# Two-layer adaptively modulated trunk with token mixing and routed experts

A Trainium2 kernel in Tile, and a series of changes to it. Each change is traced through the code, then its result is given.

The kernel keeps the activations of 256 tokens by 1,024 channels in `xT` and runs two layers on them, each with a modulated norm, two token mixers, a merge and sixteen routed experts. The modulation vector `mod` has 48 columns per layer: the prologue computes the first sixteen for layer 0, and `ada_piece` computes the others from streamed weights before the experts start. Expert weights come as chunks that `fetch` places round-robin over the ring pools in `slots`. Seven units of experts pass through `hidden`, `turn`, `down` and `scatter`, and `rest` serves tokens above the capacities inside conditional blocks. Pools open and close on exit stacks, and dependencies between tiles order the engines and the DMA queues.

## The kernel

This version passes the check below. Parts that the changes do not touch are left out, as marked.

~~~python
import itertools
import math
from contextlib import ExitStack, contextmanager
import numpy as np
import concourse.bass as bass
import concourse.tile as tile
from concourse import mybir
from concourse._compat import with_exitstack
F32 = mybir.dt.float32
F32R = mybir.dt.float32r
I32 = mybir.dt.int32
AF = mybir.ActivationFunctionType
ALU = mybir.AluOpType
AX = mybir.AxisListType
T = 256
D = 1024
L = 2
NK = D // 128
NE = 16
FIRST = (4, 5, 12, 13)
CAPS = (32,) * 5 + (64,) * 6 + (96,)
UNITS = (((0, 32), (1, 32), (2, 32), (3, 32)), ((11, 96), (4, 32)), ((5, 64), (6, 64)), ((7, 64), (8, 64)), ((9, 64), (10, 64)))
LATER = 0
PW = (1, 2, 4, 12)
STEPS = "x0 p0 x1 p1 a i0 a i1 k c0 a b x2 p2 h0 i2 a c1 x3 h1 p3 i3 a q0 z c2 c3 q1 m4 r"
K = dict(mlo=0, olo=0, at='a', pt='a', ss='v', ch=0, kp='v', bon='p', al='v', ysq='p', ya='p', yc='v', tha='p', ar='p', m='v', rsq='a', rope='p', ps=(2, 2, 2, 1, 1), mab=(0, 0, 0))
MS, MP, MQ = K["mab"]
XB = 4
SQV = 0
DUM = 0
RA_N, RB_N, RC_N, RE_N = 3, 5, 7, 2
NEG = -1e30
TINY = float(np.finfo(np.float32).tiny)
DEC = 0.5 * math.exp(-0.5)
GELU_C = math.sqrt(2.0 / math.pi)
MAGIC = float(0x5F3759DF)
V_ADA, V_NG, V_BIN, V_MU, V_W0, V_A0, V_KK, V_KA, V_RK, V_GNG, V_GNB, V_BM, V_C = (
    0, 48, 64, 78, 92, 96, 100, 104, 108, 112, 116, 120, 136)
NV = 144
C_ID, C_TRI, C_IO, C_LOW, C_KEY = 0, 128, 256, 512, 528
NC = 544
C_B64, C_SM, C_AM, C_CM, C_B8, C_LM, C_BM, C_DJ, C_RM, C_COS, C_SIN, C_CC, C_CS, C_RI, C_ST = (
    0, 128, 384, 640, 768, 896, 1088, 1096, 1104, 1360, 1376, 1392, 1400, 1408, 1410)
NR_ = 1442
R_B, R_G = 0, 1304
NR = 1304 + 256
M_WA, M_G2, M_C2, M_CP, M_WG = 0, 512, 1024, 1280, 1312
NM = 1312 + 192
def _rope(pos):
    inv = np.power(np.float32(500000.0), -np.arange(8, dtype=np.float32) * np.float32(2.0) / np.float32(16))
    ang = pos.astype(np.float32)[:, None] * inv[None, :].astype(np.float32)
    return np.cos(ang).astype(np.float32), np.sin(ang).astype(np.float32)
def _constants():
# ... lines 54 to 85 left out
    c[:32, C_CC:C_CC + 8] = np.tile(co, (2, 1))
    c[:32, C_CS:C_CS + 8] = np.tile(si, (2, 1))
    c[:, C_ST:C_ST + 32] = (p % 32)[:, None] == np.arange(32)[None, :]
    c[:, C_RI] = p >= 31
    c[:, C_RI + 1] = 1.0
    return np.concatenate([m_, c], axis=1)
@with_exitstack
def tile_trunk(ctx: ExitStack, tc: tile.TileContext, a: dict, layers=L, dump=None):
    nc = tc.nc
    ve, ac, po, pe, sp = nc.vector, nc.scalar, nc.gpsimd, nc.tensor, nc.sync
    dump = dump or (lambda *x: None)
    cst = ctx.enter_context(tc.tile_pool(name="cst", bufs=1))
    ringa = ctx.enter_context(tc.tile_pool(name="ringa", bufs=RA_N, reuse_waits="tile"))
    ringd = ctx.enter_context(tc.tile_pool(name="ringd", bufs=1, reuse_waits="tile"))
    lay = ctx.enter_context(tc.tile_pool(name="lay", bufs=1))
    tn = ctx.enter_context(tc.tile_pool(name="tn", bufs=2))
    phase = {}
    def psum_phase(name, **bufs):
        if phase:
            phase["stack"].close()
        phase["stack"] = ExitStack()
        phase["pool"] = phase["stack"].enter_context(
            tc.tile_pool(name="ps" + name, bufs=2, space=bass.MemoryType.PSUM, reuse_waits="tile"))
        phase["bufs"] = bufs
    def ps(tag):
        return phase["pool"].tile([128, 512], F32, name="ps_" + tag, tag=tag, bufs=phase["bufs"][tag])
    C = cst.tile([128, NC], F32, name="C")
    ac.dma_start(C[:, 0:128], a["cst"][:, 0:128])
    ident = C[:, C_ID:C_ID + 128]
    ones = cst.tile([128, 128], F32, name="ones")
    ve.memset(ones, 1.0)
    mhalf = cst.tile([128, 1], F32, name="mhalf")
    ve.memset(mhalf, -0.5)
    xT = cst.tile([128, NK, T], F32, name="xT")
    rw = cst.tile([128, NK * NE + NE], F32, name="rw")
    @contextmanager
    def later(n):
        tc.cur_priority += n
        yield
        tc.cur_priority -= n
    def load(name, *idx, pool=None):
        w = (pool or ringa).tile([128, 2048], F32, name="w", tag="w")
        src = a[name]
        for i in idx:
            src = src[i]
        sp.dma_start(w, src)
        return w
    def rsqrt_n(x, n, pool, parts=128):
        it = pool.tile([128, n], I32, name="rs_i", tag=f"rs_i{n}", bufs=2)[:parts]
        h = pool.tile([128, n], F32, name="rs_h", tag=f"rs_h{n}", bufs=2)[:parts]
        t = pool.tile([128, n], F32, name="rs_t", tag=f"rs_t{n}", bufs=2)[:parts]
# ... lines 137 to 140 left out
        for i in range(3):
            ve.tensor_mul(t, y, y)
            ve.tensor_mul(t, t, h)
            y2 = pool.tile([128, n], F32, name="rs_y", tag=f"rs_y{n}_{i % 2}", bufs=2)[:parts]
# ... lines 145 to 147 left out
    def rsqrt(x, n, pool, parts=128):
        if n not in PW:
            return rsqrt_n(x, n, pool, parts)
        y = pool.tile([128, n], F32, name="rs", tag=f"rs{n}")[:parts]
        persist["pow"] = po.tensor_tensor(y, x, mhalf[:parts].to_broadcast([parts, n]), op=ALU.pow)
        return y
    ENG = {"p": po, "v": ve, "a": ac}
    def cp(e, out, x):
        if e == "a":
            ac.activation(out, x, AF.Copy)
        else:
            ENG[e].tensor_copy(out, x)
    def sqr(e, out, x):
        if e == "a":
            ac.activation(out, x, AF.Square)
        else:
            ENG[e].tensor_mul(out, x, x)
    def bc(ap, shape):
        return ap.to_broadcast(shape)
    def load_vec(l):
        v = lay.tile([128, NV], F32, name="vec", tag="vec", bufs=2)
        ac.dma_start(v, a["vec"][l])
        return v
    def ada_begin(v):
        cs = lay.tile([128, NK], F32, name="cs", tag="cs")
        ac.activation(cs, v[:, V_C:V_C + 8], AF.Tanh, scale=0.5)
        ve.tensor_scalar(cs, cs, 0.5, 0.5, op0=ALU.mult, op1=ALU.add)
        ve.tensor_mul(cs, cs, v[:, V_C:V_C + 8])
        return cs
    def ada_piece(l, ci, mod, v, crow):
        for r in range(2):
            w = load("ada", l, ci, r, pool=ringd).rearrange("p (j k) -> p j k", j=2)
            for j in range(2):
                o = 4 * ci + 2 * r + j
                ve.tensor_tensor_reduce(w[:, j, :], w[:, j, :], crow, 1.0, 0.0, op0=ALU.mult, op1=ALU.add,
                                        accum_out=mod[:, o:o + 1])
        ve.tensor_add(mod[:, ci * 4:ci * 4 + 4], mod[:, ci * 4:ci * 4 + 4], v[:, V_ADA + ci * 4:V_ADA + ci * 4 + 4])
    def sumsq(p, d, sq):
        ac.activation(sq, xT[:, d, :], AF.Square)
        for tt in range(2):
            pe.matmul(p[:, tt:tt + 1], lhsT=sq[:, tt * 128:tt * 128 + 128], rhs=ones[:, 0:1],
                      start=(d == 0 and tt == 0), stop=(d == NK - 1), skip_group_check=True)
    def norm_rs(p):
        ms = tn.tile([128, 2], F32, name="ms", tag="ms")
        ve.tensor_scalar(ms, p[:, 0:2], 1.0 / D, 1e-6, op0=ALU.mult, op1=ALU.add)
        return rsqrt(ms, 2, tn)
    def norm_gain(v, which, mod, sc0):
        G = tn.tile([128, NK], F32, name="ng", tag="ng")
        ve.scalar_tensor_tensor(G, mod[:, sc0:sc0 + 8], 1.0, v[:, V_NG + 8 * which:V_NG + 8 * which + 8],
                                op0=ALU.add, op1=ALU.mult)
        return G
    def rs_rows(rs):
        pr = ps("tr")
        for tt in range(2):
            pe.matmul(pr[:, tt * 128:tt * 128 + 128], lhsT=rs[:, tt:tt + 1].to_broadcast([128, 128]), rhs=ident,
                      start=True, stop=True)
        return pr
    def norm_apply(h2, pr, G, mod, sh0, room):
        for k in range(NK):
            t = room[k // 4][:, k % 4]
            sh = mod[:, sh0 + k:sh0 + k + 1]
            ve.scalar_tensor_tensor(t, xT[:, k, :], G[:, k:k + 1], pr[:, 0:T], op0=ALU.mult, op1=ALU.mult)
            ac.activation(h2[0][:, k, :], t, AF.Identity, bias=sh)
            ve.scalar_tensor_tensor(h2[1][:, k, :], t, sh, h2[0][:, k, :].bitcast(F32), op0=ALU.add, op1=ALU.subtract)
    def split(hi, lo, x, e=ve):
        ac.activation(hi, x, AF.Copy)
        e.tensor_sub(lo, x, hi.bitcast(F32))
    def split_w(pool, w, e=ve):
        wh, wl = [pool.tile([128, NK, 128], F32R, name=f"w2{i}", tag=f"w2{i}") for i in range(2)]
        split(wh, wl, w, e)
        return wh, wl
    def mm3(out, w2, x2, ks=range(NK)):
        for j in range(2):
            for k in ks:
                for i in range(2 - j):
                    pe.matmul(out, lhsT=w2[i][:, k, :], rhs=x2[j][:, k, :], start=(k == ks[0] and not (i or j)),
                              stop=(k == ks[-1] and j == 1), skip_group_check=True)
    persist = {}
    psum_phase("A0", **dict(zip(("mm", "tr", "rw", "sq", "rc"), K["ps"])))
    v = load_vec(0)
    sp.dma_start(xT, a["x"])
    cs = ada_begin(v)
    pss = ps("sq")
    for k in range(NK):
        sq = tn.tile([128, T], F32, name="nt1", tag="nt1")
        sumsq(pss, k, sq)
    persist["pr"] = rs_rows(norm_rs(pss))
    mod = lay.tile([128, 48], F32, name="mod", tag="mod", bufs=2)
    with tc.tile_pool(name="start", bufs=8, reuse_waits="tile") as start:
        csx = start.tile([128, NK, 32], F32, name="csx", tag="csx", bufs=1)
        ve.tensor_copy(csx, bc(cs.unsqueeze(2), [128, NK, 32]))
        part = start.tile([128, 1], F32, name="part", tag="part", bufs=1)
        ve.memset(part, 1.0 / 32)
        for ci in range(4):
            p = ps("mm")
            for r in range(2):
                w = load("ada0", ci, r, pool=start)
                for j in range(4):
                    pe.matmul(p[32 * j:32 * j + 32, :], lhsT=csx[:, 4 * r + j], rhs=w[:, 512 * j:512 * j + 512],
                              start=(r == 0), stop=(r == 1), skip_group_check=True)
            rows_ = start.tile([128, 512], F32, name="adar", tag="adar", bufs=2)
            ac.activation(rows_, p, AF.Copy)
            p = ps("tr")
            for j in range(4):
                pe.matmul(p[:, j:j + 1], lhsT=rows_[:, 128 * j:128 * j + 128], rhs=part, start=True, stop=True)
            ve.tensor_add(mod[:, ci * 4:ci * 4 + 4], p[:, 0:4], v[:, V_ADA + ci * 4:V_ADA + ci * 4 + 4])
    persist["mod"], persist["vec"] = mod, v
    ve.tensor_copy(C[0:1, 128:129], mod[0:1, 0:1])
    sp.dma_start(C[:, 128:], a["cst"][:, 128:NC])
    for l in range(layers):
        mod, v = persist["mod"], persist["vec"]
        persist["pow0"] = persist["pow"]
        todo = [(l, ci, mod, v) for ci in range(4, 12)]
        if l + 1 < layers:
            mod2, v2 = lay.tile([128, 48], F32, name="mod", tag="mod", bufs=2), load_vec(l + 1)
            persist["mod"], persist["vec"] = mod2, v2
            todo += [(l + 1, ci, mod2, v2) for ci in range(4)]
        def pair(name, pool):
            return [pool.tile([128, NK, T], F32R, name=f"{name}{i}", tag=f"{name}{i}") for i in range(2)]
        h2 = pair("h2", lay)
        P = ExitStack()
        wk = P.enter_context(tc.tile_pool(name=f"wk{l}", bufs=1, reuse_waits="tile"))
        wsp = P.enter_context(tc.tile_pool(name=f"wsp{l}", bufs=2, reuse_waits="tile"))
        def parts(k, n):
            return [wsp.tile([128, 1024], F32R, name=f"w2{i}", tag=f"w2{i}")[:, 0:k * n].rearrange("p (k n) -> p k n", k=k)
                    for i in range(2)]
        R = lay.tile([128, NR_], F32, name="R", tag="R")
        if l == 0:
            ve.tensor_copy(R[0:1, 0:1], mod[0:1, 4:5])
            sp.dma_start(R, a["cst"][:, NC:])
        row = wk.tile([128, NR], F32, name="row")
        mis = wk.tile([128, NM], F32, name="mis")
# ... lines 280 to 284 left out
        hv = wk.tile([128, 8], F32, name="hv")
        ve.tensor_scalar(hv, v[:, V_W0:V_W0 + 8], 0.5, None, op0=ALU.mult)
        hka = wk.tile([128, 8], F32, name="hka")
        ve.tensor_scalar(hka[:, 0:4], v[:, V_KA:V_KA + 4], 0.5, None, op0=ALU.mult)
        ve.tensor_scalar(hka[:, 4:8], v[:, V_KA:V_KA + 4], -0.5, 1.0, op0=ALU.mult, op1=ALU.add)
        omu = wk.tile([128, 28], F32, name="omu")
        ve.tensor_scalar(omu[:, 0:14], v[:, V_MU:V_MU + 14], -1.0, 1.0, op0=ALU.mult, op1=ALU.add)
        ve.tensor_mul(omu[:, 14:28], omu[:, 0:14], v[:, V_BIN:V_BIN + 14])
        hbm = wk.tile([128, 16], F32, name="hbm")
        ve.tensor_scalar(hbm, v[:, V_BM:V_BM + 16], 0.5, None, op0=ALU.mult)
        yaT = wk.tile([128, 4, T], F32, name="yaT")
        win = persist.pop("win", {})
        def wcol(ci, l=l, win=win):
            if ci not in win:
                win[ci] = load("win", l, ci).rearrange("p (k n) -> p k n", k=4 if 8 <= ci < 12 else NK)
            return win[ci]
        NA = ExitStack()
        nka = NA.enter_context(tc.tile_pool(name=f"nka{l}", bufs=1, reuse_waits="tile", side="right"))
        RP = ExitStack()
        rk3 = RP.enter_context(tc.tile_pool(name=f"ri{l}", bufs=1, reuse_waits="tile", side="right"))
        rk2 = RP.enter_context(tc.tile_pool(name=f"rk{l}", bufs=1, reuse_waits="tile", side="right"))
        RQ = ExitStack()
        rk1 = RQ.enter_context(tc.tile_pool(name=f"rp{l}", bufs=1, reuse_waits="tile"))
        def rt(shape, name, bufs=1, dt=F32):
            return (rk3 if name in ("Xs", "TT", "Tm", "Al") else rk2).tile([128] + shape, dt, name=name, tag=name, bufs=bufs)
        def rp(shape, name, bufs=1, dt=F32):
            return rk1.tile([128] + shape, dt, name=name, tag=name, bufs=bufs)
# ... lines 312 to 330 left out
        crow = lay.tile([128, D], F32, name="crow", tag="crow")
# ... lines 332 to 338 left out
        TL = rp([T], "TL")
# ... lines 340 to 358 left out
        def channels(p):
            cols = [((2 + 3 * p + i) // 2, 128 * ((2 + 3 * p + i) % 2)) for i in range(3)]
            xr, xk, xv = rp([T], "xr", XB), rp([T], "xk", XB), rp([T], "xv", XB)
            proj(cols[0], p, xr)
            proj(cols[1], 4 + p, xk)
            proj(cols[2], 8 + p, xv)
            xs[p] = xr, xk, xv
        def prep(p):
# ... lines 367 to 381 left out
            GP = rt([4, 65], "GP", 2)
# ... lines 383 to 412 left out
            BK = rp([4, 128], "BK", 1)
# ... lines 414 to 416 left out
            AR, AT, RB = ARs[p % 2], ATs[p % 2], RBs[p % 2]
# ... lines 418 to 433 left out
            SC = rt([4, 256], "SC", 2)
# ... lines 435 to 447 left out
            UV = rt([4, 128], "UV", 2)
# ... lines 449 to 458 left out
        def inverse(p, AR, AT, RB, SC, UV, bkt, GP, gT, bon):
            heads = [slice(64 * h, 64 * h + 64) for h in range(2)]
            def products(p, x, y):
                for c in range(4):
                    for s in heads:
                        pe.matmul(p[s, c * 64:c * 64 + 64], lhsT=x[s, c, :], rhs=y(s, c), start=True, stop=True,
                                  skip_group_check=True)
                return p[:, 0:256].rearrange("p (c n) -> p c n", c=4)
            def turned(x):
                p = products(ps("rw"), x, lambda s, c: ident[s, s])
                y = rt([4, 64], "Tm", 2)
                ac.activation(y, p, AF.Copy)
                return y
# ... lines 472 to 481 left out
            AB = rt([8, 4, 8], "AB", 1)
            ac.activation(AB.rearrange("p s c t -> p (s c t)"), pab[:, 0:256], AF.Copy)
            X = rt([4, 8], "X", 2)
# ... lines 485 to 489 left out
            TT = rt([4, 64], "TT", 2)
# ... lines 491 to 493 left out
            for li in range(3):
# ... lines 495 to 502 left out
                TT = TTn
# ... lines 504 to 506 left out
        def chain(p, TTd, AR, AT, RB, SC, UV, bkt, GP, gT, bon):
            S = None
            pRY, pUS = ps("sq"), ps("rc")
            pR, pY = pRY[:, 0:256], pRY[:, 256:512]
            for c in range(4):
# ... lines 512 to 553 left out
                if c < 3:
                    S = Sn
# ... lines 556 to 563 left out
            var = rt([4], "var")
            ve.tensor_reduce(var, ysq, axis=AX.X, op=ALU.add)
            ve.tensor_scalar(var, var, 1.0 / 64, 64e-5, op0=ALU.mult, op1=ALU.add)
            rstd = rsqrt(var, 4, rk2)
# ... lines 568 to 574 left out
            for u in range(2):
                for h in range(2):
                    ac.activation(yt4[64 * h:64 * h + 64, :, u, :], pyt4[64 * u:64 * u + 64, :, h, :], AF.Copy)
            ve.scalar_tensor_tensor(yt, yt, v[:, V_GNG + p:V_GNG + p + 1], bon, op0=ALU.mult, op1=ALU.add)
            ENG[K["ya"]].tensor_mul(yaT[:, p, :], yt, gT)
        def ada_step():
            if todo:
                ada_piece(*todo.pop(0), crow)
        merged = iter(range(16))
        def merges(n):
            for j in itertools.islice(merged, n):
                w = wcol(12 + j // 2)
                p = ps("mm")
                w2 = parts(NK, 128)
                split(*w2, w[:, :, 128 * (j % 2):128 * (j % 2) + 128])
                mm3(p[:, 0:T], w2, h2)
                ac.activation(mth[:, j, :], p[:, 0:T], AF.Tanh, scale=0.5, bias=hbm[:, j:j + 1])
        def nt(shape, name, bufs=1, dt=F32, pool=None):
            return (pool or nka).tile([128] + shape, dt, name=name, tag=name, bufs=bufs)
        QK = nt([2, 12, 64], "QK")
        KC = nt([2, 256], "KC")
        VS = nt([2, 2, 128], "VS")
        GT = nt([2, 24], "GT")
        def tok(p, w2, k0, kn, n):
            for tt in range(2):
                for k in range(k0, k0 + kn):
                    for i, j in ((0, 0), (1, 0), (0, 1)):
                        pe.matmul(p[tt][:, 0:n], lhsT=h2[j][:, k, tt * 128:tt * 128 + 128], rhs=w2[i][:, k - k0, :],
                                  start=(k == 0 and not (i or j)), stop=(k == NK - 1 and j == 1), skip_group_check=True)
        def rows2(o, n):
            return row[:, o:o + n].unsqueeze(1).to_broadcast([128, 2, n])
# ... lines 606 to 608 left out
        KCZ = nt([2, 32], "KCZ")
        VC = nt([4, 64], "VC")
# ... lines 611 to 732 left out
        for step in STEPS.split():
# ... lines 734 to 738 left out
            elif step[0] == "p":
# ... lines 740 to 744 left out
                if n == 3:
                    RQ.close()
                    mg = P.enter_context(tc.tile_pool(name=f"mg{l}", bufs=1, reuse_waits="tile"))
                    mth = mg.tile([128, 16, T], F32, name="mth")
                    ybT = mg.tile([128, 4, T], F32, name="ybT")
# ... lines 750 to 769 left out
        NP = ExitStack()
        nkb = NP.enter_context(tc.tile_pool(name=f"nkb{l}", bufs=1, reuse_waits="tile", side="right"))
        def nt(shape, name, bufs=1, dt=F32):
            return nkb.tile([128] + shape, dt, name=name, tag=name, bufs=bufs)
        KZ = nt([2, 2, T], "KZ")
# ... lines 775 to 810 left out
        for g in range(2):
            E = []
            for qt in range(2):
                n = 128 * (qt + 1)
                S_ = nt([4, 2, n], f"S{qt}", 2)
# ... lines 816 to 843 left out
            for hp in range(2):
# ... lines 845 to 847 left out
                for i in range(2):
                    r = 2 * hp + i
                    PT = PTs[:, 768 * i:768 * i + 768].rearrange("p (b n) -> p b n", b=2)
                    for b in range(2):
# ... lines 852 to 854 left out
                        pe.transpose(p[:, 256:384], E[1][:, r, b, 128:256], ident)
                        cp("a" if b else K["pt"], PT[:, b, :], p[:, 0:384])
                    pts.append(PT)
                po_ = ps("rc")
                for b in range(2):
                    for i in range(2):
                        pe.matmul(po_[64 * i:64 * i + 64, 0:256], lhsT=VS[:, 0, b, 64 * g:64 * g + 64],
                                  rhs=pts[i][:, b, 0:256], start=(b == 0), stop=False, skip_group_check=True)
                    for i in range(2):
                        pe.matmul(po_[64 * i:64 * i + 64, 128:256], lhsT=VS[:, 1, b, 64 * g:64 * g + 64],
                                  rhs=pts[i][:, b, 256:384], start=False, stop=False, skip_group_check=True)
                for i in range(2):
                    pe.matmul(po_[64 * i:64 * i + 64, 0:256], lhsT=VC[:, 2 * hp + i, :], rhs=PcT[:, g, :],
                              start=False, stop=True, skip_group_check=True)
                ac.activation(ybT[:, 2 * g + hp, :], po_[:, 0:256], AF.Copy)
        dump(f"yb{l}", ybT)
        merges(16)
        while todo:
            ada_step()
        NP.close()
        NA.close()
        E_ = ExitStack()
        ringb = E_.enter_context(tc.tile_pool(name=f"ringb{l}", bufs=RB_N, reuse_waits="tile", side="right"))
        bg = E_.enter_context(tc.tile_pool(name=f"bg{l}", bufs=1, reuse_waits="tile", side="right"))
        U = ExitStack()
        wsu = U.enter_context(tc.tile_pool(name=f"wsu{l}", bufs=2, reuse_waits="tile", side="right"))
        mx_ = P.enter_context(tc.tile_pool(name=f"mx{l}", bufs=1, reuse_waits="tile"))
        y2, m2 = pair("y2", mx_), pair("h2", lay)
        gmh = tn.tile([128, NK], F32, name="gmh", tag="gmh")
        ve.tensor_scalar(gmh, mod[:, 16:24], 0.5, None, op0=ALU.mult)
        wu = [load("up", l, i, pool=ringb).rearrange("p (k n) -> p k n", k=4) for i in range(4)]
        wo = [load("wout", l, q, pool=ringb).rearrange("p (k n) -> p k n", k=NK) for q in range(4)]
        units = [[(FIRST[0], 64), (FIRST[1], 64)], [(FIRST[2], 64), (FIRST[3], 64)]]
        units += [[(("s", q), n) for q, n in u] for u in UNITS]
        chunks = [(e, m, r) for u in units for m in range(3) for r in range(2) for e, n in u]
        loaded, places_, done = {}, {}, [0]
        slots = []
        def expert(e):
            if isinstance(e, int):
                return e
            if e not in places_:
                q = e[1]
                places_[e] = nc.values_load(order[0:1, q:q + 1], engines=(mybir.EngineType.SP,), min_val=0, max_val=NE - 1)
            return places_[e]
        def fetch(n=0):
            done[0] += n
            while len(loaded) < min(done[0] + len(slots), len(chunks)):
                i = len(loaded)
                e, m, r = chunks[i]
                w = slots[i % len(slots)].tile([128, 2048], F32, name="w", tag="w")
                sp.dma_start(w, a["exp"][l, expert(e), m, r])
                loaded[chunks[i]] = w
        for k in range(4):
            split(y2[0][:, k, :], y2[1][:, k, :], yaT[:, k, :])
            split(y2[0][:, 4 + k, :], y2[1][:, 4 + k, :], ybT[:, k, :])
        for j in range(NK):
            p = ps("mm")
            w2 = [wsu.tile([128, NK, 128], F32R, name=f"w2{i}", tag=f"w2{i}") for i in range(2)]
            for i in range(2):
                ks = slice(4 * i, 4 * i + 4)
                split(w2[0][:, ks], w2[1][:, ks], wu[2 * (j // 4) + i][:, :, (j % 4) * 128:(j % 4) * 128 + 128])
                mm3(p[:, i * 256:i * 256 + 256], w2, y2, range(4 * i, 4 * i + 4))
            ms_ = wsp.tile([128, 1024], F32, name="ms_", tag="w20")
# ... lines 918 to 921 left out
            split(m2[0][:, j, :], m2[1][:, j, :], m)
        P.close()
        ringc = E_.enter_context(tc.tile_pool(name=f"ringc{l}", bufs=RC_N, reuse_waits="tile"))
        slots += [ringa] * RA_N + [ringd] + [ringc] * RC_N + [ringb] * RB_N
        fetch()
        G2 = lay.tile([128, NK], F32, name="G2", tag="G2")
        ve.scalar_tensor_tensor(G2, mod[:, 32:40], 1.0, v[:, V_NG + 8:V_NG + 16], op0=ALU.add, op1=ALU.mult)
        hb = lay.tile([128, 1280], F32, name="hb", tag="R")
        hs = hb[:, 0:512]
        rwg = hs[:, 0:128].rearrange("p (k e) -> p k e", e=NE)
        ve.tensor_mul(rwg, rw[:, 0:NK * NE].rearrange("p (k e) -> p k e", e=NE), bc(G2.unsqueeze(2), [128, NK, NE]))
        ht = bg.tile([128, 2, D], F32, name="ht", tag="ht")
        pL = ps("rc")
        for d in range(NK):
            pe.matmul(pL[0:16, 64:65], lhsT=rw[:, 16 * d:16 * d + 16], rhs=mod[:, 24 + d:25 + d], start=(d == 0),
                      stop=(d == NK - 1), skip_group_check=True)
        lg = tn.tile([128, 128], F32, name="lg", tag="nt1")
        ve.tensor_copy(lg[0:16], pL[0:16, 64:65].to_broadcast([16, 128]))
        pl = ps("tr")
        pe.transpose(pl[:, 0:16], lg[0:16], ident[0:16, 0:16])
        lb = lay.tile([128, 16], F32, name="lb", tag="lb")
        ac.activation(lb, pl[:, 0:16], AF.Copy)
        ss = tn.tile([128, 2, 4], F32, name="ss", tag="ss")
        for d in range(NK):
# ... lines 946 to 949 left out
            if d % 2:
# ... lines 951 to 955 left out
                junk = [tn.tile([128, T], F32, name="nt1", tag="nt1") for _ in range(2)]
# ... lines 957 to 969 left out
        mo = E_.enter_context(tc.tile_pool(name=f"mo{l}", bufs=1, reuse_waits="tile"))
        def mt(shape, name, bufs=1, dt=F32):
            return mo.tile([128] + shape, dt, name=name, tag=name, bufs=bufs)
        gfh = mt([NK], "gfh")
        ve.tensor_scalar(gfh, mod[:, 40:48], 0.5, None, op0=ALU.mult)
        ms = tn.tile([128, 2], F32, name="ms", tag="ms")
# ... lines 976 to 1017 left out
        def low_part(q):
            for tt in range(2):
                ve.scalar_tensor_tensor(htl[:, tt, 256 * q:256 * q + 256], ht[:, tt, 256 * q:256 * q + 256], rs[:, tt:tt + 1],
                                        hth[:, tt, 256 * q:256 * q + 256].bitcast(F32), op0=ALU.mult, op1=ALU.subtract)
# ... lines 1022 to 1031 left out
        pe.matmul(pC[:, 0:32], lhsT=tri, rhs=sel.rearrange("p a e -> p (a e)"), start=True, stop=False, skip_group_check=True)
        pe.matmul(pC[:, 16:32], lhsT=ones, rhs=sel[:, 0, :], start=False, stop=True, skip_group_check=True)
        for tt in range(2):
            pe.matmul(pC[:, 32:48], lhsT=ones, rhs=sel[:, tt, :], start=(tt == 0), stop=(tt == 1), skip_group_check=True)
        rkp = mt([2, 16], "rkp")
        ve.scalar_tensor_tensor(rkp, pC[:, 0:32].rearrange("p (a e) -> p a e", a=2), 1.0, sel, op0=ALU.add, op1=ALU.mult)
        ve.tensor_scalar(rkp, rkp, -1.0, None, op0=ALU.add)
        num = mt([16], "num")
        ve.tensor_copy(num, pC[:, 32:48])
        psum_phase(f"M{l}", mm=4, tr=2, rw=2)
        ohTs = [mt([T], f"ohT{i}", dt=F32R) for i in range(2)]
        sws = [mt([1], f"sw{i}") for i in range(3)]
        ys = lay.tile([128, 2, 512], F32R, name="ys", tag="crow")
        xeA = mt([NK, T], "xeA")
        xeB = bg.tile([128, 2, D], F32, name="xeB", tag="ht").rearrange("p a n -> p (a n)").rearrange("p (k t) -> p k t", k=NK)
        xes = [xeA, xeB]
        iota = C[:, C_IO:C_IO + 256]
        def gather(OH, xe, n=T):
            for kq in range(4):
                p = ps("rw")
                for k in range(2):
                    kk_ = 2 * kq + k
                    for i, h in enumerate((hth, htl)):
                        for tt in range(2):
                            pe.matmul(p[:, k * 256:k * 256 + n], lhsT=h[:, tt, kk_ * 128:kk_ * 128 + 128], rhs=OH[:, tt, 0:n],
                                      start=(i == 0 and tt == 0), stop=(i == 1 and tt == 1), skip_group_check=True)
                for k in range(2):
                    kk_ = 2 * kq + k
                    ac.activation(xe[:, kk_, 0:n], p[:, k * 256:k * 256 + n], AF.Identity, scale=G2[:, kk_:kk_ + 1],
                                  bias=mod[:, 24 + kk_:25 + kk_])
        def first(x, i):
            return x.rearrange("p t (a e) -> p t a e", a=2)[:, :, i, 4:6]
        def blocks_of(i):
            if i < 2:
                return [(first(rkp, i), first(wt, i), 2, 64)]
            u = UNITS[i - 2]
            if len({n for _, n in u}) == 1:
                q, n = u[0]
                return [(srt[:, 0:2, q:q + len(u)], srt[:, 2:4, q:q + len(u)], len(u), n)]
            return [(srt[:, 0:2, q:q + 1], srt[:, 2:4, q:q + 1], 1, n) for q, n in u]
        OHs = {}
        def pick(us, xe, then=None):
            OH = mt([2, 256], "OH", 1, F32R)
            o = 0
            for i in us:
                OHs[i] = OH[:, :, o:o + 128]
                for rk, _, m, n in blocks_of(i):
                    out = OH[:, :, o:o + m * n].rearrange("p t (e s) -> p t e s", e=m)
                    made = ve.tensor_tensor(out, iota[:, 0:n].unsqueeze(1).unsqueeze(1).to_broadcast([128, 2, m, n]),
                                            rk.unsqueeze(3).to_broadcast([128, 2, m, n]), op=ALU.is_equal)
                    o += m * n
            if then:
                with tc.issue_after(made.ins):
                    then()
            gather(OH, xe, o)
# ... lines 1087 to 1094 left out
        def prepare(i):
            OW = mt([2, 128], "OW")
            o = 0
            for _, w, m, n in blocks_of(i):
                ve.tensor_mul(OW[:, :, o:o + m * n].rearrange("p t (e s) -> p t e s", e=m),
                              OHs[i][:, :, o:o + m * n].bitcast(F32).rearrange("p t (e s) -> p t e s", e=m),
                              w.unsqueeze(3).to_broadcast([128, 2, m, n]))
                o += m * n
            spread(OW, sws[i % 2], ((ohTs[i % 2], slice(0, 128)),))
        def gated(p_g, p_u, sw, h):
            for i in range(2):
                o = slice(256 * i, 256 * i + 256)
                ac.activation(h[:, o], p_g[:, o], AF.Tanh, scale=0.5)
                ve.scalar_tensor_tensor(h[:, o], h[:, o], 1.0, p_g[:, o], op0=ALU.add, op1=ALU.mult)
                ve.scalar_tensor_tensor(h[:, o], p_u[:, o], sw, h[:, o], op0=ALU.mult, op1=ALU.mult)
        def turn(h, parts, hsT):
            for i in range(2):
                p = ps("tr")
                for f in range(2):
                    pe.transpose(p[:, f * parts:f * parts + parts], h[:, 256 * i + f * 128:256 * i + f * 128 + 128],
                                 ident[0:parts, 0:parts])
                ac.activation(hsT[:, 2 * i:2 * i + 2].rearrange("p f s -> p (f s)"), p[:, 0:2 * parts], AF.Copy)
        def scatter(p, cols, pss=None, store=False):
            split(ys[:, 0], ys[:, 1], p)
            for j in range(0, len(cols), 2):
                p = ps("rw")
                for i, (d, o, ohT) in enumerate(cols[j:j + 2]):
                    for n in range(2):
                        pe.matmul(p[:, i * 256:i * 256 + 256], lhsT=ys[:, n, o:o + 128], rhs=ohT, start=(n == 0), stop=(n == 1),
                                  skip_group_check=True)
                for i, (d, o, ohT) in enumerate(cols[j:j + 2]):
                    ve.scalar_tensor_tensor(xT[:, d, :], p[:, i * 256:i * 256 + 256], gfh[:, d:d + 1], xT[:, d, :],
                                            op0=ALU.mult, op1=ALU.add)
                    if store:
                        sp.dma_start(a["out"][:, d, :], xT[:, d, :])
                    if pss is not None:
                        sumsq(pss, d, xes[0][:, d, :])
        def lanes(i):
            o = 0
            for e, n in units[i]:
                for w in (64,) if n == 64 else (32,) * (n // 32):
                    yield e, o, w
                    o += w
        def hidden(i):
            xe = xes[(i // 2) % 2]
            pg, pu = ps("mm"), ps("mm")
            for m, p in ((0, pg), (1, pu)):
                for r in range(2):
                    for k in range(4 * r, 4 * r + 4):
                        for e, o, n in lanes(i):
                            w = loaded[e, m, r].rearrange("p (k n) -> p k n", k=4)
                            x = 128 * (i % 2) + o
                            pe.matmul(p[o:o + n, :], lhsT=xe[:, k, x:x + n], rhs=w[:, k % 4, :],
                                      start=(k == 0), stop=(k == NK - 1), skip_group_check=True)
                    fetch(len(units[i]))
            gated(pg, pu, sws[i % 2], hs)
        def down(i, hsT):
            p2 = [ps("mm"), ps("mm")]
            for r in range(2):
                for g, n in itertools.product(range(2), repeat=2):
                    for e, o, m in lanes(i):
                        w = loaded[e, 2, r].rearrange("p (k n) -> p k n", k=2)
                        pe.matmul(p2[n][o:o + m, :], lhsT=hsT[:, 2 * r + g, o:o + m],
                                  rhs=w[:, g, n * 512:n * 512 + 512], start=(r + g == 0), stop=(r + g == 2), skip_group_check=True)
                fetch(len(units[i]))
            return p2
        lo, hi = slice(0, 64), slice(64, 128)
        def rest(xe):
            with tc.If(nc.values_load(over[0:1, 16:17], min_val=0, max_val=T) > 0, preferred_fallthrough_block=False):
                rk2 = mt([2, 16], "rk2")
                ve.tensor_sub(rk2, rkp, cap.unsqueeze(1).to_broadcast([128, 2, 16]))
                OW = scr[:, 0:256].rearrange("p (a s) -> p a s", a=2)
                for e in range(NE):
                    n = nc.values_load(over[0:1, e:e + 1], min_val=0, max_val=T)
                    with tc.If(n > 0):
                        wl = {(m, r): load("exp", l, e, m, r, pool=ringb if m or r else ringe) for m in range(3) for r in range(2)}
                        OH = mt([2, 256], "OH", 1, F32R)
                        for tt in range(2):
                            ve.tensor_scalar(OH[:, tt], iota, rk2[:, tt, e:e + 1], None, op0=ALU.is_equal)
                        gather(OH, xe)
                        def block(b):
                            for tt in range(2):
                                for i in range(2):
                                    ve.tensor_scalar(OW[:, tt, 64 * i:64 * i + 64], iota[:, 64 * b:64 * b + 64], rk2[:, tt, e:e + 1],
                                                     wt[:, tt, e:e + 1], op0=ALU.is_equal, op1=ALU.mult)
                            ohTx = mt([2, T], "OH", 1, F32R)
                            po.memset(ohTx.bitcast(F32), 0.0)
                            spread(OW, sws[2], ((ohTx[lo, 0], lo), (ohTx[hi, 1], hi)))
                            p = ps("mm")
                            for k in range(NK):
                                for m in range(2):
                                    w = wl[m, k // 4].rearrange("p (k n) -> p k n", k=4)
                                    pe.matmul(p[64 * m:64 * m + 64, :], lhsT=xe[:, k, 64 * b:64 * b + 64], rhs=w[:, k % 4, :],
                                              start=(k == 0), stop=(k == NK - 1), skip_group_check=True)
                            gated(p[0:64], p[64:128], sws[2][0:64], scr[0:64])
                            turn(scr[0:64], 64, hsTs[1])
                            p = ps("mm")
                            for f in range(4):
                                w = wl[2, f // 2].rearrange("p (k n) -> p k n", k=2)
                                for m in range(2):
                                    pe.matmul(p[64 * m:64 * m + 64, :], lhsT=hsTs[1][:, f, :], rhs=w[:, f % 2, 512 * m:512 * m + 512],
                                              start=(f == 0), stop=(f == 3), skip_group_check=True)
                            scatter(p, [(d, 128 * (d % 4), ohTx[:, d // 4]) for d in range(NK)])
                        block(0)
                        for b in range(1, 4):
                            with tc.If(n > 64 * b):
                                block(b)
        def sort():
            key = mt([16], "key")
            ve.scalar_tensor_tensor(key, num, 16.0, C[:, C_KEY:C_KEY + 16], op0=ALU.mult, op1=ALU.add)
            t = hb[:, 512:1280].rearrange("p (a b c) -> p a b c", a=4, b=12)
            t2 = t.rearrange("p a b c -> p (a b c)")[:, 0:256].rearrange("p (a b) -> p a b", a=16)
            ve.tensor_tensor(t2, key.unsqueeze(1).to_broadcast([128, 16, 16]), key.unsqueeze(2).to_broadcast([128, 16, 16]),
                             op=ALU.is_lt)
            rank = mt([16], "rank")
            ve.tensor_reduce(rank, t2, axis=AX.X, op=ALU.add)
            perm = hs[:, 128:320].rearrange("p (a b) -> p a b", a=12)
            ve.tensor_tensor(perm, rank.unsqueeze(1).to_broadcast([128, 12, 16]),
                             iota[:, 0:12].unsqueeze(2).to_broadcast([128, 12, 16]), op=ALU.is_equal)
            ve.tensor_mul(t[:, 0], perm, iota[:, 0:16].unsqueeze(1).to_broadcast([128, 12, 16]))
            ve.tensor_reduce(order_, t[:, 0], axis=AX.X, op=ALU.add)
            ve.tensor_copy(order, order_)
            for x, o in ((rkp, 0), (wt, 2)):
                ve.tensor_mul(t[:, o:o + 2], x.unsqueeze(2).to_broadcast([128, 2, 12, 16]),
                              perm.unsqueeze(1).to_broadcast([128, 2, 12, 16]))
            ve.tensor_reduce(srt, t, axis=AX.X, op=ALU.add)
            ve.tensor_scalar(cap, rank, 4.5, -32.0, op0=ALU.is_lt, op1=ALU.mult)
            ve.tensor_scalar(key, rank, 11.0, 32.0, op0=ALU.is_equal, op1=ALU.mult)
            ve.scalar_tensor_tensor(cap, cap, 64.0, key, op0=ALU.add, op1=ALU.add)
            ve.tensor_sub(key, num, cap)
            ve.tensor_scalar(key, key, 0.0, None, op0=ALU.max)
            ve.tensor_copy(over[:, 0:16], key)
            ve.tensor_reduce(rank[:, 0:1], key, axis=AX.X, op=ALU.max)
            ve.tensor_copy(over[:, 16:17], rank[:, 0:1])
        order_, srt, cap = mt([12], "order_"), mt([4, 12], "srt"), mt([16], "cap")
        order, over = mt([12], "order", dt=I32), mt([17], "over", dt=I32)
        ringe = E_.enter_context(tc.tile_pool(name=f"ringe{l}", bufs=RE_N, reuse_waits="tile"))
        slots += [ringe] * RE_N
        fetch()
        pick((0, 1), xes[0], lambda: [low_part(q) for q in range(1, 4)])
        prepare(0)
        sort()
        for i in range(len(units)):
            last = i == len(units) - 1
            hidden(i)
            if last:
                if l + 1 < layers:
                    persist["win"] = {ci: load("win", l + 1, ci).rearrange("p (k n) -> p k n", k=NK) for ci in range(RA_N - 1)}
                rest(xes[1 - (i // 2) % 2])
            turn(hs, 128, hsTs[0])
            p2 = down(i, hsTs[0])
            if last and l + 1 < layers:
                persist["win"][RA_N - 1] = load("win", l + 1, RA_N - 1).rearrange("p (k n) -> p k n", k=NK)
            if not last:
                if i % 2:
                    pick([j for j in (i + 1, i + 2) if j < len(units)], xes[((i + 1) // 2) % 2])
                prepare(i + 1)
            pss = ps("mm") if last and l + 1 < layers else None
            for n in range(2):
                scatter(p2[n], [(d, 128 * (d % 4), ohTs[i % 2]) for d in range(4 * n, 4 * n + 4)], pss,
                        last and l + 1 == layers)
            if pss is not None:
                persist["rs"] = norm_rs(pss)
        E_.close()
        if l + 1 < layers:
            psum_phase(f"A{l + 1}", **dict(zip(("mm", "tr", "rw", "sq", "rc"), K["ps"])))
            persist["pr"] = rs_rows(persist["rs"])
        dump(f"xo{l}", xT)
    phase["stack"].close()
def _layout(inp):
# ... lines 1265 to 1267 left out
    def col(v, n):
        return v.reshape(n, 128).T
    vec, rows, mis, win, cmpw, up, out = [], [], [], [], [], [], []
    for l in range(L):
        b = f["b_in"][l]
# ... lines 1273 to 1311 left out
def kernel(**inputs):
# ... lines 1313 to 1316 left out
    a = {k[3:]: nc.dram_tensor(k, v.shape, mybir.dt.from_np(v.dtype), kind="ExternalInput").ap() for k, v in arrays.items()}
    w_out = a.pop("out")
    a["wout"] = w_out
    a["out"] = nc.dram_tensor("y", (128, NK, T), F32, kind="ExternalOutput").ap()
# ... lines 1321 to 1326 left out
~~~

## The check

Each version is built for the chip and then run in the instruction-level simulator with its race detector on. The run must end, and the outputs must be finite and agree with the reference within bounds. A version can fail by a data race (a PSUM bank conflict among them), a semaphore race, a deadlock, NaN or inf, wrong values, a read of memory that it has not written, or a refusal by the build. The simulator fills memory that was never written with NaN and refuses most reads of bytes that still belong to an earlier tile. Tile gives a tile its slot at its first write; tiles of one tag take their slots in the order in which the code first writes them, while other ready work may be reordered; a deadlock over slots is found when the kernel is built.

## Change 1, to the kernel above

This one passes the check and is taken as given; a later change starts from it.

~~~diff
--- before.py
+++ after.py
@@ -114,6 +114,8 @@
     ident = C[:, C_ID:C_ID + 128]
     ones = cst.tile([128, 128], F32, name="ones")
     ve.memset(ones, 1.0)
+    part32 = cst.tile([128, 1], F32, name="part32")
+    ve.memset(part32, 1.0 / 32)
     mhalf = cst.tile([128, 1], F32, name="mhalf")
     ve.memset(mhalf, -0.5)
     xT = cst.tile([128, NK, T], F32, name="xT")
@@ -164,9 +166,9 @@
             ENG[e].tensor_mul(out, x, x)
     def bc(ap, shape):
         return ap.to_broadcast(shape)
-    def load_vec(l):
+    def load_vec(l, e=ac):
         v = lay.tile([128, NV], F32, name="vec", tag="vec", bufs=2)
-        ac.dma_start(v, a["vec"][l])
+        e.dma_start(v, a["vec"][l])
         return v
     def ada_begin(v):
         cs = lay.tile([128, NK], F32, name="cs", tag="cs")
~~~

## Change 2, to the kernel above

~~~diff
--- before.py
+++ after.py
@@ -261,11 +261,12 @@
         if l + 1 < layers:
             mod2, v2 = lay.tile([128, 48], F32, name="mod", tag="mod", bufs=2), load_vec(l + 1)
             persist["mod"], persist["vec"] = mod2, v2
-            todo += [(l + 1, ci, mod2, v2) for ci in range(4)]
+            nxt = mod2, v2
         def pair(name, pool):
             return [pool.tile([128, NK, T], F32R, name=f"{name}{i}", tag=f"{name}{i}") for i in range(2)]
         h2 = pair("h2", lay)
         P = ExitStack()
+        adp = P.enter_context(tc.tile_pool(name=f"adp{l}", bufs=2, reuse_waits="tile"))
         wk = P.enter_context(tc.tile_pool(name=f"wk{l}", bufs=1, reuse_waits="tile"))
         wsp = P.enter_context(tc.tile_pool(name=f"wsp{l}", bufs=2, reuse_waits="tile"))
         def parts(k, n):
~~~

The change replaces the four next-layer entries that were added to todo with an assignment to nxt, and opens a two-buffer pool adp on the stack P. Two things are to be checked: whether columns 0 to 15 of mod2 are written before the next layer reads them, and whether adp fits beside wk and wsp and closes in order with P.

Layer 0's `todo` starts as `[(l, ci, mod, v) for ci in range(4, 12)]`. `ada_piece` writes columns `ci * 4` to `ci * 4 + 3`, so these eight pieces fill columns 16 to 47 of layer 0's `mod`. The replaced entries had `ci` 0 to 3 and wrote columns 0 to 15 of `mod2`. The line `nxt = mod2, v2` issues no instruction. In layer 1 `mod` is that `mod2`, and its own eight pieces again begin at column 16.

A layer's first norm takes its scale and shift from the first sixteen columns, which the prologue fills for layer 0 with `for ci in range(4)`. `norm_gain` reads `mod[:, sc0:sc0 + 8]` and `norm_apply` reads `mod[:, sh0 + k:sh0 + k + 1]`. In layer 1 these reads meet columns of `mod2` that have no writer.

`adp` receives no tile, so it takes no bytes beside `wk` and `wsp`, and being entered first on `P` it closes last. The fault is layer 1's read of unwritten `mod2`.

Verdict: it reads memory that it has not written, or goes out of bounds.

Result: the version read memory that it had not written, or went out of bounds.

~~~text
RuntimeError: Attempt to read data for sbuf tensor mod_223 (id: 38) accessed memory that's uninitialized
~~~

## Change 3, on top of change 1

~~~diff
--- before.py
+++ after.py
@@ -28,7 +28,7 @@
 XB = 4
 SQV = 0
 DUM = 0
-RA_N, RB_N, RC_N, RE_N = 3, 5, 7, 2
+RA_N, RB_N, RC_N, RE_N = 3, 5, 8, 2
 NEG = -1e30
 TINY = float(np.finfo(np.float32).tiny)
 DEC = 0.5 * math.exp(-0.5)
@@ -96,7 +96,6 @@
     dump = dump or (lambda *x: None)
     cst = ctx.enter_context(tc.tile_pool(name="cst", bufs=1))
     ringa = ctx.enter_context(tc.tile_pool(name="ringa", bufs=RA_N, reuse_waits="tile"))
-    ringd = ctx.enter_context(tc.tile_pool(name="ringd", bufs=1, reuse_waits="tile"))
     lay = ctx.enter_context(tc.tile_pool(name="lay", bufs=1))
     tn = ctx.enter_context(tc.tile_pool(name="tn", bufs=2))
     phase = {}
@@ -176,19 +175,23 @@
         ve.tensor_scalar(cs, cs, 0.5, 0.5, op0=ALU.mult, op1=ALU.add)
         ve.tensor_mul(cs, cs, v[:, V_C:V_C + 8])
         return cs
-    def ada_piece(l, ci, mod, v, crow):
-        for r in range(2):
-            w = load("ada", l, ci, r, pool=ringd).rearrange("p (j k) -> p j k", j=2)
-            for j in range(2):
-                o = 4 * ci + 2 * r + j
-                ve.tensor_tensor_reduce(w[:, j, :], w[:, j, :], crow, 1.0, 0.0, op0=ALU.mult, op1=ALU.add,
-                                        accum_out=mod[:, o:o + 1])
+    def ada_piece(l, ci, mod, v, crow, pool):
+        for j in range(4):
+            w = pool.tile([128, D], F32, name="wa", tag="wa")
+            sp.dma_start(w, a["ada"][l, ci, j // 2, :, (j % 2) * D:(j % 2) * D + D])
+            o = 4 * ci + j
+            ve.tensor_tensor_reduce(w, w, crow, 1.0, 0.0, op0=ALU.mult, op1=ALU.add, accum_out=mod[:, o:o + 1])
         ve.tensor_add(mod[:, ci * 4:ci * 4 + 4], mod[:, ci * 4:ci * 4 + 4], v[:, V_ADA + ci * 4:V_ADA + ci * 4 + 4])
     def sumsq(p, d, sq):
         ac.activation(sq, xT[:, d, :], AF.Square)
+        j = 32 * (d % 4)
+        pe.matmul(p[j:j + 32, 0:T], lhsT=ones[:, 0:32], rhs=sq, start=(d < 4), stop=(d >= 4), skip_group_check=True)
+    def sumsq_end(p, r):
+        ac.activation(r, p[:, 0:T], AF.Copy)
+        p = ps("tr")
         for tt in range(2):
-            pe.matmul(p[:, tt:tt + 1], lhsT=sq[:, tt * 128:tt * 128 + 128], rhs=ones[:, 0:1],
-                      start=(d == 0 and tt == 0), stop=(d == NK - 1), skip_group_check=True)
+            pe.matmul(p[:, tt:tt + 1], lhsT=r[:, tt * 128:tt * 128 + 128], rhs=part32, start=True, stop=True)
+        return p
     def norm_rs(p):
         ms = tn.tile([128, 2], F32, name="ms", tag="ms")
         ve.tensor_scalar(ms, p[:, 0:2], 1.0 / D, 1e-6, op0=ALU.mult, op1=ALU.add)
@@ -238,9 +241,15 @@
     with tc.tile_pool(name="start", bufs=8, reuse_waits="tile") as start:
         csx = start.tile([128, NK, 32], F32, name="csx", tag="csx", bufs=1)
         ve.tensor_copy(csx, bc(cs.unsqueeze(2), [128, NK, 32]))
-        part = start.tile([128, 1], F32, name="part", tag="part", bufs=1)
-        ve.memset(part, 1.0 / 32)
-        for ci in range(4):
+        x2 = start.tile([128, NK, T], F32, name="x2", tag="x2", bufs=1)
+        ac.activation(x2, xT, AF.Square)
+        sq = start.tile([128, T], F32, name="sq", tag="sq", bufs=1)
+        ve.tensor_reduce(sq, x2.rearrange("p k t -> p t k"), axis=AX.X, op=ALU.add)
+        pss = ps("sq")
+        for tt in range(2):
+            pe.matmul(pss[:, tt:tt + 1], lhsT=sq[:, tt * 128:tt * 128 + 128], rhs=ones[:, 0:1], start=True, stop=True)
+        persist["pr"] = rs_rows(norm_rs(pss))
+        for ci in (2, 0, 3, 1):
             p = ps("mm")
             for r in range(2):
                 w = load("ada0", ci, r, pool=start)
@@ -249,9 +258,9 @@
                               start=(r == 0), stop=(r == 1), skip_group_check=True)
             rows_ = start.tile([128, 512], F32, name="adar", tag="adar", bufs=2)
             ac.activation(rows_, p, AF.Copy)
-            p = ps("tr")
+            p = ps("rw")
             for j in range(4):
-                pe.matmul(p[:, j:j + 1], lhsT=rows_[:, 128 * j:128 * j + 128], rhs=part, start=True, stop=True)
+                pe.matmul(p[:, j:j + 1], lhsT=rows_[:, 128 * j:128 * j + 128], rhs=part32, start=True, stop=True)
             ve.tensor_add(mod[:, ci * 4:ci * 4 + 4], p[:, 0:4], v[:, V_ADA + ci * 4:V_ADA + ci * 4 + 4])
     persist["mod"], persist["vec"] = mod, v
     ve.tensor_copy(C[0:1, 128:129], mod[0:1, 0:1])
@@ -268,6 +277,7 @@
             return [pool.tile([128, NK, T], F32R, name=f"{name}{i}", tag=f"{name}{i}") for i in range(2)]
         h2 = pair("h2", lay)
         P = ExitStack()
+        adp = P.enter_context(tc.tile_pool(name=f"adp{l}", bufs=2, reuse_waits="tile"))
         wk = P.enter_context(tc.tile_pool(name=f"wk{l}", bufs=1, reuse_waits="tile"))
         wsp = P.enter_context(tc.tile_pool(name=f"wsp{l}", bufs=2, reuse_waits="tile"))
         def parts(k, n):
@@ -581,7 +591,7 @@
             ENG[K["ya"]].tensor_mul(yaT[:, p, :], yt, gT)
         def ada_step():
             if todo:
-                ada_piece(*todo.pop(0), crow)
+                ada_piece(*todo.pop(0), crow, adp)
         merged = iter(range(16))
         def merges(n):
             for j in itertools.islice(merged, n):
@@ -870,9 +880,10 @@
                               start=False, stop=True, skip_group_check=True)
                 ac.activation(ybT[:, 2 * g + hp, :], po_[:, 0:256], AF.Copy)
         dump(f"yb{l}", ybT)
+        while todo:
+            merges(2)
+            ada_step()
         merges(16)
-        while todo:
-            ada_step()
         NP.close()
         NA.close()
         E_ = ExitStack()
@@ -924,7 +935,7 @@
             split(m2[0][:, j, :], m2[1][:, j, :], m)
         P.close()
         ringc = E_.enter_context(tc.tile_pool(name=f"ringc{l}", bufs=RC_N, reuse_waits="tile"))
-        slots += [ringa] * RA_N + [ringd] + [ringc] * RC_N + [ringb] * RB_N
+        slots += [ringa] * RA_N + [ringc] * RC_N + [ringb] * RB_N
         fetch()
         G2 = lay.tile([128, NK], F32, name="G2", tag="G2")
         ve.scalar_tensor_tensor(G2, mod[:, 32:40], 1.0, v[:, V_NG + 8:V_NG + 16], op0=ALU.add, op1=ALU.mult)
@@ -1256,7 +1267,7 @@
                 scatter(p2[n], [(d, 128 * (d % 4), ohTs[i % 2]) for d in range(4 * n, 4 * n + 4)], pss,
                         last and l + 1 == layers)
             if pss is not None:
-                persist["rs"] = norm_rs(pss)
+                persist["rs"] = norm_rs(sumsq_end(pss, xes[0][:, 0, :]))
         E_.close()
         if l + 1 < layers:
             psum_phase(f"A{l + 1}", **dict(zip(("mm", "tr", "rw", "sq", "rc"), K["ps"])))
~~~

The change replaces ringd with a per-layer pool adp, sums squares in four partition groups finished by sumsq_end, and adds a second prologue norm inside start. Two things are to be checked: whether norm_apply reads only a persist["pr"] made from complete sums, given the earlier prologue loop that remains, and whether each start flag in sumsq clears only its own 32-partition group of p.

The remaining loop ends in `persist["pr"] = rs_rows(norm_rs(pss))`, where `pss[:, 0:2]` now holds partial sums of tokens 0 and 1. All 128 partitions are written, so that row is finite. Inside `start`, `x2` squares `xT`, `tensor_reduce` adds eight blocks, and a matmul with `ones[:, 0:1]` adds 128 partitions: 1,024 terms for every token. The second assignment replaces `persist["pr"]` before `for l in range(layers)`, and tag `tr` has two slots for the two rows. The incomplete row has no reader.

`sumsq` writes `p[j:j + 32, 0:T]` with `j` at 0, 32, 64 and 96 for `d` 0 to 3, and again for 4 to 7. The Trainium skill's page "PSUM — Partial Sum Buffer" confines a start's clear to the bank and the 32-partition quadrants written. Each quadrant therefore gets one start and one addition. `sumsq_end` weights 32 equal rows by 1/32 in each of four groups, which gives the full sum, and `part32` lives in `cst` throughout.

Verdict: it passes the check.

Result: the version passed the check.

## Change 4, to the kernel above

~~~diff
--- before.py
+++ after.py
@@ -184,9 +184,14 @@
         ve.tensor_add(mod[:, ci * 4:ci * 4 + 4], mod[:, ci * 4:ci * 4 + 4], v[:, V_ADA + ci * 4:V_ADA + ci * 4 + 4])
     def sumsq(p, d, sq):
         ac.activation(sq, xT[:, d, :], AF.Square)
+        j = 32 * (d % 4)
+        pe.matmul(p[j:j + 32, 0:T], lhsT=ones[:, 0:32], rhs=sq, start=(d < 4), stop=(d >= 4), skip_group_check=True)
+    def sumsq_end(p, r):
+        ac.activation(r, p[:, 0:T], AF.Copy)
+        p = ps("tr")
         for tt in range(2):
-            pe.matmul(p[:, tt:tt + 1], lhsT=sq[:, tt * 128:tt * 128 + 128], rhs=ones[:, 0:1],
-                      start=(d == 0 and tt == 0), stop=(d == NK - 1), skip_group_check=True)
+            pe.matmul(p[:, tt:tt + 1], lhsT=r[:, tt * 128:tt * 128 + 128], rhs=part, start=True, stop=True)
+        return p
     def norm_rs(p):
         ms = tn.tile([128, 2], F32, name="ms", tag="ms")
         ve.tensor_scalar(ms, p[:, 0:2], 1.0 / D, 1e-6, op0=ALU.mult, op1=ALU.add)
~~~

The change makes sumsq accumulate per-token sums in four 32-partition groups of p and defines sumsq_end to combine them through part. Two things are to be checked: whether pss[:, 0:2] holds each token's full sum of squares wherever norm_rs reads it, and whether part is still a live tile wherever sumsq_end runs.

`norm_rs` reads `p[:, 0:2]` and takes partition q of column `tt` as token `128 * tt + q`. The new `sumsq` puts tokens along the free axis instead: `p[j:j + 32, 0:T]` holds, in 32 equal rows, each token's sum over blocks `d` and `d + 4`. Column 0 is token 0 and column 1 is token 1, in four partial sums of 256 channels each. Both callers still pass the raw tile: `rs_rows(norm_rs(pss))` in the prologue and `persist["rs"] = norm_rs(pss)` after the last unit.

So every token of the first half is scaled from a partial sum of token 0, and every token of the second half from one of token 1, with a quarter of the channels divided by the full `D`. The four groups cover 128 partitions and 256 columns, so the values are finite.

`part` belongs to pool `start`, which closes before the layers. The diff defines `sumsq_end` but adds no call of it, so that lifetime is never tested. Both layers' first norms are scaled wrongly, and the output is wrong.

Verdict: it gives wrong values.

Result: the version gave wrong values.

~~~text
output 0 (1, 256, 1024): relative error 2.160e+00 (under 2e-2 is asked for); farthest at (0, 142, 350): -52.0530891418457 for 2.8078534603118896
~~~

## Change 5, on top of change 3

~~~diff
--- before.py
+++ after.py
@@ -28,7 +28,7 @@
 XB = 4
 SQV = 0
 DUM = 0
-RA_N, RB_N, RC_N, RE_N = 3, 5, 8, 2
+RA_N, RB_N, RC_N, RE_N = 3, 5, 7, 2
 NEG = -1e30
 TINY = float(np.finfo(np.float32).tiny)
 DEC = 0.5 * math.exp(-0.5)
@@ -198,8 +198,9 @@
         return rsqrt(ms, 2, tn)
     def norm_gain(v, which, mod, sc0):
         G = tn.tile([128, NK], F32, name="ng", tag="ng")
-        ve.scalar_tensor_tensor(G, mod[:, sc0:sc0 + 8], 1.0, v[:, V_NG + 8 * which:V_NG + 8 * which + 8],
-                                op0=ALU.add, op1=ALU.mult)
+        for i in (0, 4):
+            o = V_NG + 8 * which + i
+            ve.scalar_tensor_tensor(G[:, i:i + 4], mod[:, sc0 + i:sc0 + i + 4], 1.0, v[:, o:o + 4], op0=ALU.add, op1=ALU.mult)
         return G
     def rs_rows(rs):
         pr = ps("tr")
@@ -229,14 +230,9 @@
                               stop=(k == ks[-1] and j == 1), skip_group_check=True)
     persist = {}
     psum_phase("A0", **dict(zip(("mm", "tr", "rw", "sq", "rc"), K["ps"])))
-    v = load_vec(0)
+    v = load_vec(0, sp)
     sp.dma_start(xT, a["x"])
     cs = ada_begin(v)
-    pss = ps("sq")
-    for k in range(NK):
-        sq = tn.tile([128, T], F32, name="nt1", tag="nt1")
-        sumsq(pss, k, sq)
-    persist["pr"] = rs_rows(norm_rs(pss))
     mod = lay.tile([128, 48], F32, name="mod", tag="mod", bufs=2)
     with tc.tile_pool(name="start", bufs=8, reuse_waits="tile") as start:
         csx = start.tile([128, NK, 32], F32, name="csx", tag="csx", bufs=1)
@@ -1157,9 +1153,12 @@
                         for e, o, n in lanes(i):
                             w = loaded[e, m, r].rearrange("p (k n) -> p k n", k=4)
                             x = 128 * (i % 2) + o
-                            pe.matmul(p[o:o + n, :], lhsT=xe[:, k, x:x + n], rhs=w[:, k % 4, :],
-                                      start=(k == 0), stop=(k == NK - 1), skip_group_check=True)
+                            mm = pe.matmul(p[o:o + n, :], lhsT=xe[:, k, x:x + n], rhs=w[:, k % 4, :],
+                                           start=(k == 0), stop=(k == NK - 1), skip_group_check=True)
                     fetch(len(units[i]))
+                if behind:
+                    with tc.issue_after(mm.ins):
+                        behind.pop(0)()
             gated(pg, pu, sws[i % 2], hs)
         def down(i, hsT):
             p2 = [ps("mm"), ps("mm")]
@@ -1247,6 +1246,7 @@
         pick((0, 1), xes[0], lambda: [low_part(q) for q in range(1, 4)])
         prepare(0)
         sort()
+        behind = []
         for i in range(len(units)):
             last = i == len(units) - 1
             hidden(i)
@@ -1263,9 +1263,12 @@
                     pick([j for j in (i + 1, i + 2) if j < len(units)], xes[((i + 1) // 2) % 2])
                 prepare(i + 1)
             pss = ps("mm") if last and l + 1 < layers else None
-            for n in range(2):
-                scatter(p2[n], [(d, 128 * (d % 4), ohTs[i % 2]) for d in range(4 * n, 4 * n + 4)], pss,
-                        last and l + 1 == layers)
+            def half(n, i=i, p2=p2, pss=pss, store=last and l + 1 == layers):
+                scatter(p2[n], [(d, 128 * (d % 4), ohTs[i % 2]) for d in range(4 * n, 4 * n + 4)], pss, store)
+            behind += [lambda n=n, h=half: h(n) for n in range(2)]
+            if last:
+                while behind:
+                    behind.pop(0)()
             if pss is not None:
                 persist["rs"] = norm_rs(sumsq_end(pss, xes[0][:, 0, :]))
         E_.close()
~~~

The change sets RC_N to 7, drops the first prologue norm, splits norm_gain, and defers each unit's scatter halves behind the next unit's hidden matmuls. Two things are to be checked: whether the ringb and ringe slots that rest needs hold no chunk read only by the later down, and whether p2 and ohTs stay intact, within four mm slots, until the deferred halves read them.

`slots` holds 3 `ringa`, 7 `ringc` and 5 `ringb` entries, then 2 `ringe`: 17 in all, with `ringb` at 10 to 14. The units make 96 chunks, and the last unit's down weights are 92 to 95. `fetch` takes `slots[i % len(slots)]`, and 95 % 17 is 10, so chunk 95 lies in `ringb`. Only `down(6)` reads it, and `rest` is called before `down(6)`.

For one expert `rest` loads six tiles, one from `ringe` and five from `ringb`. A `tc.If` block is scheduled as one unit, so all five `ringb` slots must be free, and four are. The fifth is released by `down(6)`. Its `p2` tiles have tag `mm`, behind the `ps("mm")` tiles inside the block, and one tag's tiles are first written in code order. The block waits for `down(6)`, and `down(6)` waits for the block.

The other place holds: two `p2` with `pg` and `pu` fill four `mm` slots, and `ohTs[i % 2]` is rewritten by `prepare(i + 2)`, after `hidden(i + 1)` has popped both halves.

Verdict: it deadlocks.

Result: the version deadlocked.

~~~text
DeadlockException: Deadlock detected!
Tile R_12046 (needed by I-12137, InstDMACopy from kernel.py::337) is waiting for a slot of tag 'R' (without tag= or offset=, a tile's tag is its name) of pool 'lay' (bufs=1); all of that tag's slots are held by hb_3775.
Tile w_5475 (needed by I-5455, BassTileConditionalBlock from kernel.py::1175) is waiting for a slot of tag 'w' (without tag= or offset=, a tile's tag is its name) of pool 'ringb0' (bufs=5); only 1 of that tag's slots is held (by w_5262), but this control-flow block can't start until as many are free as its body uses.
Tile crow_12139 (needed by I-12140, InstDMACopy from kernel.py::340) is waiting for a slot of tag 'crow' (without tag= or offset=, a tile's tag is its name) of pool 'lay' (bufs=1); all of that tag's slots are held by ys_4156.
[cut]
~~~

## Change 6, on top of change 3

~~~diff
--- before.py
+++ after.py
@@ -29,6 +29,7 @@
 SQV = 0
 DUM = 0
 RA_N, RB_N, RC_N, RE_N = 3, 5, 8, 2
+LAG = 6
 NEG = -1e30
 TINY = float(np.finfo(np.float32).tiny)
 DEC = 0.5 * math.exp(-0.5)
@@ -198,8 +199,9 @@
         return rsqrt(ms, 2, tn)
     def norm_gain(v, which, mod, sc0):
         G = tn.tile([128, NK], F32, name="ng", tag="ng")
-        ve.scalar_tensor_tensor(G, mod[:, sc0:sc0 + 8], 1.0, v[:, V_NG + 8 * which:V_NG + 8 * which + 8],
-                                op0=ALU.add, op1=ALU.mult)
+        for i in (0, 4):
+            o = V_NG + 8 * which + i
+            ve.scalar_tensor_tensor(G[:, i:i + 4], mod[:, sc0 + i:sc0 + i + 4], 1.0, v[:, o:o + 4], op0=ALU.add, op1=ALU.mult)
         return G
     def rs_rows(rs):
         pr = ps("tr")
@@ -229,14 +231,9 @@
                               stop=(k == ks[-1] and j == 1), skip_group_check=True)
     persist = {}
     psum_phase("A0", **dict(zip(("mm", "tr", "rw", "sq", "rc"), K["ps"])))
-    v = load_vec(0)
+    v = load_vec(0, sp)
     sp.dma_start(xT, a["x"])
     cs = ada_begin(v)
-    pss = ps("sq")
-    for k in range(NK):
-        sq = tn.tile([128, T], F32, name="nt1", tag="nt1")
-        sumsq(pss, k, sq)
-    persist["pr"] = rs_rows(norm_rs(pss))
     mod = lay.tile([128, 48], F32, name="mod", tag="mod", bufs=2)
     with tc.tile_pool(name="start", bufs=8, reuse_waits="tile") as start:
         csx = start.tile([128, NK, 32], F32, name="csx", tag="csx", bufs=1)
@@ -272,7 +269,7 @@
         if l + 1 < layers:
             mod2, v2 = lay.tile([128, 48], F32, name="mod", tag="mod", bufs=2), load_vec(l + 1)
             persist["mod"], persist["vec"] = mod2, v2
-            todo += [(l + 1, ci, mod2, v2) for ci in range(4)]
+            nxt = mod2, v2
         def pair(name, pool):
             return [pool.tile([128, NK, T], F32R, name=f"{name}{i}", tag=f"{name}{i}") for i in range(2)]
         h2 = pair("h2", lay)
@@ -900,7 +897,9 @@
         units = [[(FIRST[0], 64), (FIRST[1], 64)], [(FIRST[2], 64), (FIRST[3], 64)]]
         units += [[(("s", q), n) for q, n in u] for u in UNITS]
         chunks = [(e, m, r) for u in units for m in range(3) for r in range(2) for e, n in u]
-        loaded, places_, done = {}, {}, [0]
+        if l + 1 < layers:
+            chunks += [("ada", ci, r) for ci in (2, 0, 3, 1) for r in range(2)]
+        loaded, places_, done, ahead = {}, {}, [0], []
         slots = []
         def expert(e):
             if isinstance(e, int):
@@ -915,8 +914,12 @@
                 i = len(loaded)
                 e, m, r = chunks[i]
                 w = slots[i % len(slots)].tile([128, 2048], F32, name="w", tag="w")
-                sp.dma_start(w, a["exp"][l, expert(e), m, r])
                 loaded[chunks[i]] = w
+                if e == "ada":
+                    sp.dma_start(w, a["ada"][l + 1, m, r])
+                    ahead.append((done[0], m, r, w))
+                else:
+                    sp.dma_start(w, a["exp"][l, expert(e), m, r])
         for k in range(4):
             split(y2[0][:, k, :], y2[1][:, k, :], yaT[:, k, :])
             split(y2[0][:, 4 + k, :], y2[1][:, 4 + k, :], ybT[:, k, :])
@@ -1059,6 +1062,24 @@
         xeB = bg.tile([128, 2, D], F32, name="xeB", tag="ht").rearrange("p a n -> p (a n)").rearrange("p (k t) -> p k t", k=NK)
         xes = [xeA, xeB]
         iota = C[:, C_IO:C_IO + 256]
+        def crow_again():
+            x, t = xeB[:, :, 128:256], xeB[:, :, 0:128]
+            ac.dma_start(x, a["c"].rearrange("a (k n) -> a k n", k=NK).to_broadcast([128, NK, 128]))
+            ac.activation(t, x, AF.Tanh, scale=0.5)
+            po.tensor_scalar(t, t, 0.5, 0.5, op0=ALU.mult, op1=ALU.add)
+            po.tensor_mul(x, x, t)
+            return x
+        def ada_ahead(n):
+            while ahead and ahead[0][0] + n <= done[0]:
+                _, ci, r, w = ahead.pop(0)
+                mod2, v2 = nxt
+                for i in range(2):
+                    o = 4 * ci + 2 * r + i
+                    x = w[:, i * D:i * D + D]
+                    ve.tensor_tensor_reduce(x, x, crow2, 1.0, 0.0, op0=ALU.mult, op1=ALU.add, accum_out=mod2[:, o:o + 1])
+                if r:
+                    s = slice(ci * 4, ci * 4 + 4)
+                    ve.tensor_add(mod2[:, s], mod2[:, s], v2[:, V_ADA + ci * 4:V_ADA + ci * 4 + 4])
         def gather(OH, xe, n=T):
             for kq in range(4):
                 p = ps("rw")
@@ -1160,6 +1181,7 @@
                             pe.matmul(p[o:o + n, :], lhsT=xe[:, k, x:x + n], rhs=w[:, k % 4, :],
                                       start=(k == 0), stop=(k == NK - 1), skip_group_check=True)
                     fetch(len(units[i]))
+                    ada_ahead(LAG)
             gated(pg, pu, sws[i % 2], hs)
         def down(i, hsT):
             p2 = [ps("mm"), ps("mm")]
@@ -1170,6 +1192,7 @@
                         pe.matmul(p2[n][o:o + m, :], lhsT=hsT[:, 2 * r + g, o:o + m],
                                   rhs=w[:, g, n * 512:n * 512 + 512], start=(r + g == 0), stop=(r + g == 2), skip_group_check=True)
                 fetch(len(units[i]))
+                ada_ahead(LAG)
             return p2
         lo, hi = slice(0, 64), slice(64, 128)
         def rest(xe):
@@ -1258,10 +1281,13 @@
             p2 = down(i, hsTs[0])
             if last and l + 1 < layers:
                 persist["win"][RA_N - 1] = load("win", l + 1, RA_N - 1).rearrange("p (k n) -> p k n", k=NK)
+                ada_ahead(0)
             if not last:
                 if i % 2:
                     pick([j for j in (i + 1, i + 2) if j < len(units)], xes[((i + 1) // 2) % 2])
                 prepare(i + 1)
+                if i == 3 and l + 1 < layers:
+                    crow2 = crow_again()
             pss = ps("mm") if last and l + 1 < layers else None
             for n in range(2):
                 scatter(p2[n], [(d, 128 * (d % 4), ohTs[i % 2]) for d in range(4 * n, 4 * n + 4)], pss,
~~~

The change computes the next layer's first sixteen mod2 columns from ada chunks streamed behind the expert chunks, drops the old prologue norm, and splits norm_gain. Two things are to be checked: whether ada_ahead reads every ada tile held in ringb before rest needs those slots, and whether crow2, a three-dimensional view of xeB, matches its operands and stays unwritten until its last read.

The experts make 96 chunks, and the `ada` chunks are 96 to 103. Of 18 `slots`, `ringb` is 11 to 15, so chunks 101, 102 and 103 lie there. `done[0]` is 84 when unit 6 starts; 101 was fetched at 84, and 102 and 103 follow at 86. `hidden(6)` steps through 86, 88, 90 and 92, calling `ada_ahead(LAG)` each time with `LAG` 6. Chunk 101 is popped at 90, the others at 92, all before `rest`. Chunks 92 to 95, kept for `down(6)`, lie in `ringa` and `ringc`, so five `ringb` slots come free.

`crow2` is `xeB[:, :, 128:256]`, 8 runs of 128 in the channel order of the 1,024 values in `x`. The Trainium skill's page "SBUF — State Buffer" gives every operand its own step and count pairs, so the two streams pair up. `crow_again` follows `hidden(3)`, and the first pop comes at 86. `pick` for unit 6 writes columns 0 to 127 of `xeB`, and `rest` gets `xes[0]`, so `crow2` stays intact.

Verdict: it passes the check.

Result: the version passed the check.
